# A change to a kernel

A Trainium2 kernel in raw Bass. Each change is traced through the code before it is run; then its result is given, and at the end why.

## The inputs

From the reference program:

~~~python
D_MODEL = 1024
BATCH = 1
SEQ = 256
DEPTH = 2
SB_HEAD_DIM = 64
SB_HEADS = D_MODEL // 128
SB_WIDTH = SB_HEADS * SB_HEAD_DIM
SB_BLOCK = 128
SSM_GROUP = 16
SSM_WIDTH = D_MODEL // 4
SSM_GROUPS = SSM_WIDTH // SSM_GROUP
SSM_STATE = 64
SSM_DT_MIN = 1e-3
SSM_DT_MAX = 1e-1
SSM_MAX_RE = -1e-4
CONV_WIDTH = D_MODEL // 4
CONV_K = 3
N_BRANCH = 3
IN_SIZES = (SB_WIDTH, SB_WIDTH, SB_WIDTH, SSM_WIDTH, CONV_WIDTH, CONV_WIDTH, CONV_WIDTH, N_BRANCH * D_MODEL)
IN_COLS = sum(IN_SIZES)
IN_SPLITS = [sum(IN_SIZES[:i + 1]) for i in range(len(IN_SIZES) - 1)]
FF_DIM = 7 * D_MODEL // 2
N_EXPERTS = 8
TOP_K = 2
N_DENSE = (DEPTH + 1) // 2
N_MOE = DEPTH // 2
EPS = 1e-6
kernel_name = 'hybrid_sb_s5_shortconv_moe_trunk'
~~~

The reference program's inputs, by name, type and shape:

~~~text
x: float32 [1, 256, 1024]
norm_mix: float32 [2, 1024]
w_in: float32 [2, 1024, 5632]
ssm_lambda_re: float32 [2, 16, 64]
ssm_lambda_im: float32 [2, 16, 64]
ssm_log_dt: float32 [2, 16]
ssm_b_re: float32 [2, 16, 64, 16]
ssm_b_im: float32 [2, 16, 64, 16]
ssm_c_re: float32 [2, 16, 16, 64]
ssm_c_im: float32 [2, 16, 16, 64]
ssm_d: float32 [2, 256]
ssm_w_glu: float32 [2, 256, 256]
conv_w: float32 [2, 3, 256]
w_br_a: float32 [2, 512, 1024]
w_br_b: float32 [2, 256, 1024]
w_br_c: float32 [2, 256, 1024]
w_out: float32 [2, 1024, 1024]
norm_ffn: float32 [2, 1024]
dense_w_gate: float32 [1, 1024, 3584]
dense_w_up: float32 [1, 1024, 3584]
dense_w_down: float32 [1, 3584, 1024]
moe_w_router: float32 [1, 1024, 8]
moe_w_gate: float32 [1, 8, 1024, 3584]
moe_w_up: float32 [1, 8, 1024, 3584]
moe_w_down: float32 [1, 8, 3584, 1024]
final_norm: float32 [1024]
~~~

## The kernel

This version passes the check below. Parts that the changes do not touch are left out, as marked.

~~~python
import math
import concourse.bass as bass
from concourse import mybir
from contextlib import ExitStack
def trunk_kernel(nc, x, gain_mix, w_in, lam_re, lam_im, log_dt, b_re, b_im, c_re, c_im, ssm_d, w_glu,
                 conv_w, w_br_a, w_br_b, w_br_c, w_out, gain_ffn, dense_gate, dense_up, dense_down,
                 w_router, moe_gate, moe_up, moe_down, gain_final, out):
    F32 = mybir.dt.float32
    F32R = mybir.dt.float32r
    I32 = mybir.dt.int32
    ALU = mybir.AluOpType
    ACT = mybir.ActivationFunctionType
    AX = mybir.AxisListType
    P = 128
    L = x.shape[0]
    D = x.shape[1]
    DEPTH = w_in.shape[0]
    KT = D // P
    TT = L // P
# ... lines 20 to 25 left out
    HB = 4
# ... lines 27 to 36 left out
    NE = w_router.shape[2]
    SLOTS = 96
    ROUNDS = -(-L // SLOTS)
    CAND = ROUNDS * NE
# ... lines 41 to 56 left out
    for c in range(NCH):
        EXPERT += [f"G{2 * c}", f"G{2 * c + 1}", f"U{2 * c}", f"U{2 * c + 1}"]
        EXPERT += [f"D{2 * c - 2}", f"D{2 * c - 1}"] if c else []
    EXPERT += [f"D{NHC - 2}", f"D{NHC - 1}"]
# ... lines 61 to 69 left out
    def mixer_source(l, name):
# ... lines 71 to 75 left out
        if name[0] == "g":
            return cols(w_in[l], GATE0 + GATE_OF[name[1]] * D + UC * n)
# ... lines 78 to 91 left out
    for t in range(2 * KT):
# ... lines 93 to 95 left out
        if t == 2:
            STEPS.append(("z", 1))
        if t == 3:
# ... lines 99 to 105 stand in the diff
        if t in BU_AFTER:
            STEPS.append(("bu", BU_AFTER.index(t)))
        if t == 14:
# ... lines 109 to 114 left out
    for l in range(DEPTH):
# ... lines 116 to 120 left out
    GROUPS += [("router", 0)] + [("tok", t) for t in range(4 * TT)] + [("rank", 0)]
# ... lines 122 to 132 left out
    class Group:
        def __init__(self, key, item=None):
            n = INDEX[key] if item is None else ITEM0 + ITEM_INDEX[key]
            self.n = n
            self.bank = n % WB
            self.done = n + 1 if item is None else item * IG + (n + 1)
    ctx = ExitStack()
    with ctx:
        def sb(name, shape, dt=F32):
            return ctx.enter_context(nc.sbuf_tensor(name, shape, dt))
        def sem(name):
            return ctx.enter_context(nc.semaphore(name))
# ... lines 145 to 158 left out
        slot_no = sb("slot_no", [P, SLOTS])
# ... lines 160 to 165 left out
        wr = sb("wr", [P, KT, NE])
# ... lines 167 to 180 left out
        AW = L + P
        attn = carve(HB * AW).rearrange("p (h n) -> p h n", n=AW)
# ... lines 183 to 196 left out
        xnT = merged
        x_in = arena[:, 0:TT * D].rearrange("p (t n) -> p t n", n=D)
# ... lines 199 to 209 left out
        h_tok = carve(TT * D).rearrange("p (t n) -> p t n", n=D)
        xn_tok = carve(TT * D).rearrange("p (t n) -> p t n", n=D)
        y_tok = carve(D)
        pick = carve(TT * SLOTS).rearrange("p (t n) -> p t n", n=SLOTS)
        wpick = carve(TT * SLOTS).rearrange("p (t n) -> p t n", n=SLOTS)
        combine = carve(L)
        g_row = carve(D)
        rank_c = carve(TT * CAND).rearrange("p (t n) -> p t n", n=CAND)
        wgt_c = carve(TT * CAND).rearrange("p (t n) -> p t n", n=CAND)
        logits = carve(TT * NE).rearrange("p (t n) -> p t n", n=NE)
        mask1 = carve(TT * NE).rearrange("p (t n) -> p t n", n=NE)
        mask2 = carve(TT * NE).rearrange("p (t n) -> p t n", n=NE)
        chosen = carve(TT * NE).rearrange("p (t n) -> p t n", n=NE)
        rest = carve(TT * NE).rearrange("p (t n) -> p t n", n=NE)
        order = carve(TT * NE).rearrange("p (t n) -> p t n", n=NE)
        stat = carve(TT * 8).rearrange("p (t n) -> p t n", n=8)
        XC = CAND - NE
# ... lines 227 to 230 left out
        counts = carve(NE)
        listf = carve(CAND + 2)
        neg_rank = carve((TT + 1) * NE).rearrange("p (t n) -> p t n", n=NE)
        sumsq = carve(TT)
        assert at[0] <= MERGED_AT
        out_tile = xn_tok
        items = sb("items", [P, CAND + 2], I32)
        acc = ctx.enter_context(nc.psum_tensor("acc", [P, 4, 512], F32))
        ssm_y = ctx.enter_context(nc.psum_tensor("ssm_y", [P, CT, L], F32))
        work = ctx.enter_context(nc.psum_tensor("work", [P, WB, 512], F32))
        attn_z = acc[:, :, 0:AW]
        slot_full = [sem(f"slot_full{n}") for n in range(RING)]
        work_done = sem("work_done")
        x_loaded = sem("x_loaded")
        params_loaded = sem("params_loaded")
        ssm_loaded = sem("ssm_loaded")
        glu_loaded = sem("glu_loaded")
        wr_loaded = sem("wr_loaded")
        row_loaded = sem("row_loaded")
        consts_made = sem("consts_made")
# ... lines 251 to 253 left out
        xn_ready = sem("xn_ready")
# ... lines 255 to 259 left out
        stay_ready = sem("stay_ready")
        stay_masked = sem("stay_masked")
        tail_done = sem("tail_done")
        w_ready = sem("w_ready")
        w_masked = sem("w_masked")
# ... lines 265 to 302 left out
        xe_hi_ready = sem("xe_hi_ready")
        logits_ready = sem("logits_ready")
        chosen_ready = sem("chosen_ready")
# ... lines 306 to 311 stand in the diff
        y_ready = sem("y_ready")
        rms_read = sem("rms_read")
        conv_u_ready = sem("conv_u_ready")
# ... lines 315 to 318 left out
        expd_ready = sem("expd_ready")
        h_tok_ready = sem("h_tok_ready")
        sumsq_ready = sem("sumsq_ready")
        final_rstd = sem("final_rstd")
        rows_ready = sem("rows_ready")
        out_stored = sem("out_stored")
# ... lines 325 to 329 left out
        IN_BANKS = KT * TT // 4
        H_MIXED = [IN_BANKS, IN_BANKS + KT + 4]
# ... lines 332 to 334 left out
        def reader(key, item=None):
            kind = key[0]
            if item is not None:
                t = key[1]
                return {"g": (esilu_ready, item * NCH + (t + 1)),
# ... lines 340 to 342 left out
                        "comb": (h_tok_ready, item * 2 * TT + (2 * TT + t + 1))}[kind]
# ... lines 344 to 351 left out
            if kind == "tok":
                return (tok_ready, key[1] + 1) if key[1] < 2 * TT else (h_tok_ready, key[1] - 2 * TT + 1)
# ... lines 354 to 364 left out
        PARAMS = 2 + 2 + 2 * DEPTH + 2
        HALF = KT // 2
        def unit_view(flat, name, expert=False):
            n = D if name[0] == "D" or name[:2] == "br" else CW2 if expert else UC
            return flat.rearrange("p (k n) -> p k n", n=n)
        def used_up(l, name):
            n = int(name[-1]) if name[0] not in "GUD" else int(name[1:])
            if name[0] == "D":
# ... lines 373 to 380 left out
        def item_used_up(name, i):
            n = int(name[1:])
            if name[0] == "D":
# ... lines 384 to 401 left out
        class ItemSplitter(Splitter):
            def __init__(self, split):
                self.split, self.next = split, FIRST
            def upto(self, name):
# ... lines 406 to 412 stand in the diff
                if name in ("gC0", "gB0"):
                    if name == "gB0":
                        sp.wait_ge(work_done, Group((l, "gC", KT - 1)).done)
                    elif l:
                        sp.wait_ge(work_done, Group((l - 1, "gB", KT - 1)).done)
                    w = w_br_c[l] if name == "gC0" else w_br_b[l]
                    sp.dma_start(unit_view(br_slot[:, :], "br"), rows(w)).then_inc(br_full, 16)
                if n >= RING:
                    old_l, old = STREAM[n - RING]
                    if old[:2] == "br":
                        sp.wait_ge(work_done, Group((old_l, "g" + old[2], KT - 1)).done)
                    else:
                        sp.wait_ge(lo_ready, SPLIT.index((old_l, old)) + 1)
                if name[0] in "GUD":
                    c = int(name[1:])
                    src = {"G": dense_gate, "U": dense_up, "D": dense_down}[name[0]][0]
                    src = rows(src[UC * c:UC * c + UC, :]) if name[0] == "D" else cols(src, UC * c)
                else:
                    src = mixer_source(l, name)
                sp.dma_start(unit_view(ring[:, n % RING, :], name), src).then_inc(slot_full[n % RING], 16)
            def expert(i, e, units=IU):
                for j, name in enumerate(EXPERT[:units]):
                    n = int(name[1:])
                    src = {"G": moe_gate, "U": moe_up, "D": moe_down}[name[0]]
                    w = src[0, bass.ds(e, 1), :, :].rearrange("a k n -> (a k) n")
                    if name[0] == "D":
                        w = w[UC * n:UC * n + UC, :]
                    else:
                        w = w[(n % 2) * (D // 2):(n % 2 + 1) * (D // 2), (n // 2) * CW2:(n // 2 + 1) * CW2]
                    sp.wait_ge(lo_ready, i * IU + (S0 + j - RING + 1))
                    sp.dma_start(unit_view(raw_unit(j, i), name, True), rows(w))\
                        .then_inc(slot_full[(len(STREAM) + j) % RING], 16)
            with sp.Fori(0, NE) as i:
                expert(i, i)
            sp.wait_ge(items_ready, 1)
            n_items = sp.value_load(items[0:1, CAND + 1:CAND + 2], min_val=NE, max_val=CAND)
            with sp.If(n_items > NE):
                with sp.Fori(NE, n_items) as i:
# ... lines 451 to 459 stand in the diff
                n = g.n - WB
                if item is None:
# ... lines 462 to 465 left out
                else:
                    t = ITEM_GROUPS[n - ITEM0 + IG][1]
                    pe.wait_ge(h_tok_ready, item * 2 * TT + (t + 1))
# ... lines 469 to 483 left out
            def x_tile(k, tokens=slice(0, L)):
                return (slice(0, P), k, tokens)
            def await_x(event, k):
                pe.wait_ge(xs_ready, event * KT + k + 1)
            def accumulate(out_ap, pairs, start=True, stop=True, shared=False):
                for n, (a, b) in enumerate(pairs):
                    last = nc.tensor.matmul(out_ap, a, b, start=start and n == 0,
                                            stop=stop and n == len(pairs) - 1, skip_group_check=shared)
                return last
            def sum_squares(l, part):
                g = Group(("rms", l, part))
                bank = begin(g)
                for k in range(KT):
                    pe.wait_ge(sq_ready, (2 * l + part) * KT + k + 1)
                    last = nc.tensor.matmul(bank[:, 0:L], neg_ones[:, :], xnT[:, k, :], start=k == 0,
# ... lines 499 to 506 stand in the diff
                    k, tt = (4 * t + q) // TT, (4 * t + q) % TT
                    last = nc.tensor.transpose(bank[:, q * P:q * P + P], x_in[:, tt, k * P:k * P + P],
                                               ident[:, :])
                last.then_inc(work_done, 1)
            for l in range(DEPTH):
                sum_squares(l, 0)
                for kind, t in STEPS:
# ... lines 514 to 517 left out
                    if kind in ("q", "k", "u", "h", "b", "c"):
                        w = weights(l, f"{kind}{t}")
                        for k in range(KT):
                            if kind == "q" and t == 0:
                                await_x(3 * l, k)
                            for q in range(2):
                                pairs = three(w, x_parts, x_tile(k, slice(q * P, q * P + P)), x_tile(k))
                                last = accumulate(bank[:, q * L:q * L + L], pairs, start=k == 0 and q == 0,
                                                  stop=k == KT - 1, shared=True)
                        last.then_inc(work_done, 1)
                    elif kind == "v":
                        w = weights(l, f"v{t}")
                        for tt in range(TT):
                            pairs = []
                            for k in range(KT):
                                pairs += three(x_parts, w, x_tile(k, slice(tt * P, tt * P + P)), x_tile(k))
                            last = accumulate(bank[:, tt * UC:tt * UC + UC], pairs)
                        last.then_inc(work_done, 1)
                    elif kind == "z":
# ... lines 537 to 540 left out
                        for n in range(HB):
                            h = t * HB + n
                            r = slice(DH * (h % 2), DH * (h % 2) + DH)
# ... lines 544 to 548 left out
                    elif kind == "tail":
                        pe.wait_ge(stay_masked, 2 * l + t + 1)
# ... lines 551 to 556 left out
                    elif kind == "attend":
                        pe.wait_ge(w_masked, 2 * l + t + 1)
# ... lines 559 to 600 left out
                    elif kind[0] == "g":
# ... lines 602 to 625 left out
                        accumulate(bank[:, L:2 * L], pairs).then_inc(work_done, 1)
                    elif kind == "wo":
                        w = weights(l, f"wo{t // 2}")
                        for k in range(KT):
                            if t == 0:
                                await_x(3 * l + 1, k)
                            last = accumulate(bank[:, 0:L],
                                              three(w, x_parts, x_tile(k, slice((t % 2) * P, (t % 2) * P + P)),
# ... lines 634 to 638 left out
                def dense_down_product(c):
                    w = weights(0, f"D{c}")
                    pe.wait_ge(hid_split, (c + 1) * FT)
                    for f in range(FT):
                        for n in range(KT):
                            pairs = three(w, [h_parts[:, c % 2, q, f, :] for q in range(2)],
                                          (slice(0, P), f, slice(n * P, n * P + P)), slice(0, P))
                            last = accumulate(acc[:, n // 2, (n % 2) * L:(n % 2) * L + L], pairs,
                                              start=c == 0 and f == 0 and n % 2 == 0,
                                              stop=c == NHC - 1 and f == FT - 1, shared=True)
                    last.then_inc(down_done, 1)
                for c in range(NHC):
                    for q, name in enumerate((f"G{c}", f"U{c}")):
# ... lines 652 to 657 left out
                        for k, f in order_kf:
                            if c == 0 and q == 0 and f == 0:
                                await_x(2, k)
                            last = accumulate(banks[f][:, q * L:q * L + L],
                                              three(w, x_parts, x_tile(k, slice(f * P, f * P + P)), x_tile(k)),
                                              start=k == 0, stop=k == KT - 1)
                            if q == 1 and k == KT - 1:
                                last.then_inc(work_done, 1)
                        if q == 0:
                            last.then_inc(half_done, 1)
# ... lines 668 to 679 stand in the diff
                src = xnT if t < 2 * TT else hT
                tt, half = (t % (2 * TT)) // 2, t % 2
                for q in range(4):
                    last = nc.tensor.transpose(bank[:, q * P:q * P + P],
                                               src[:, half * 4 + q, tt * P:tt * P + P], ident[:, :])
# ... lines 685 to 687 left out
            for t in range(TT):
                pairs = [(neg_ones[:, :], chosen[:, s, :]) for s in range(t)]
                accumulate(bank[:, t * NE:t * NE + NE], pairs + [(neg_incl[:, :], rest[:, t, :]),
                                                                 (neg_ones[:, :], chosen[:, t, :])])
            accumulate(bank[:, TT * NE:TT * NE + NE], [(neg_ones[:, :], chosen[:, t, :]) for t in range(TT)])\
                .then_inc(work_done, 1)
            def gather(key, item, half):
                bank = begin(Group((key, half), item), item)
                for q in range(HALF):
                    d = (half * HALF + q) * P
                    last = accumulate(bank[:, q * SLOTS:q * SLOTS + SLOTS],
                                      [(xn_tok[:, t, d:d + P], pick[:, t, :]) for t in range(TT)])
                last.then_inc(work_done, 1)
            pe.wait_ge(tok_ready, 2 * TT)
            pe.wait_ge(pick_ready, 1)
            for half in range(2):
                gather("gather0", None, half)
            pe.wait_ge(items_ready, 1)
            n_items = pe.value_load(items[0:1, CAND + 1:CAND + 2], min_val=NE, max_val=CAND)
# ... lines 707 to 712 stand in the diff
                def project(kind, c):
                    bank = begin(Group((kind, c), i), i)
                    for half in range(2):
                        w = item_weights(f"{kind.upper()}{2 * c + half}", i)
                        for k in range(HALF):
                            pairs = three(xe_parts, w, (slice(0, P), half * HALF + k, slice(0, SLOTS)),
                                          (slice(0, P), k, slice(0, CW2)))
                            last = accumulate(bank[0:SLOTS, :], pairs, start=half == 0 and k == 0,
                                              stop=half == 1 and k == HALF - 1)
                        last.then_inc(work_done if half else half_done, 1)
# ... lines 723 to 729 left out
                def down(c):
                    pe.wait_ge(eh_ready, i * NCH + (c + 1))
                    for n in range(2):
                        w = item_weights(f"D{2 * c + n}", i)
                        for f in range(FT):
                            for half in range(2):
                                pairs = three(eh_parts, w, (slice(0, P), n * FT + f, slice(0, SLOTS)),
                                              (slice(0, P), f, slice(half * 512, half * 512 + 512)))
                                last = accumulate(acc[0:SLOTS, half, :], pairs,
                                                  start=c == 0 and n == 0 and f == 0,
                                                  stop=c == NCH - 1 and n == 1 and f == FT - 1, shared=True)
# ... lines 741 to 750 left out
                pe.wait_ge(pick_ready, i + 2)
# ... lines 752 to 756 left out
                for t in range(2 * TT):
                    bank = begin(Group(("comb", t), i), i)
                    half, tt = t // TT, t % TT
                    if tt == 0:
                        pe.wait_ge(y_ready, i * 2 + (half + 1))
# ... lines 762 to 765 left out
        def _(act):
            chain = [0]
            def link(ins):
                chain[0] += 1
                ins.then_inc(act_chain, 1)
                act.wait_ge(act_chain, chain[0])
            def arrived(g):
                act.wait_ge(work_done, g.done)
                return work[:, g.bank, :]
# ... lines 775 to 784 left out
            act.dma_start(wr[:, :, :], rows(w_router[0])).then_inc(wr_loaded, 16)
# ... lines 786 to 793 left out
            def x_high(event, src, source, value):
                for k in range(KT):
                    act.wait_ge(source, value(k))
                    nc.scalar.activation(x_parts[0][:, k, :], src[:, k, :], ACT.Copy).then_inc(xs_hi_ready, 1)
            def squares(l, part):
                for k in range(KT):
# ... lines 800 to 803 left out
                    nc.scalar.activation(xnT[:, k, :], hT[:, k, :], ACT.Square).then_inc(sq_ready, 1)
# ... lines 805 to 824 left out
            for l in range(DEPTH):
# ... lines 826 to 829 left out
                for kind, t in STEPS:
# ... lines 831 to 835 left out
                    if kind == "q":
                        bank = arrived(Group((l, kind, t)))
                        nc.scalar.activation(qT[:, 2 * t:2 * t + 2, :].rearrange("p t n -> p (t n)"), bank[:, :],
                                             ACT.Copy, scale=SCALE).then_inc(q_ready, 1)
# ... lines 840 to 855 left out
                    elif kind == "tail":
                        act.wait_ge(tail_done, 2 * l + t + 1)
                        nc.scalar.activation(attn[:, :, :], attn_z, ACT.Exp).then_inc(w_ready, 1)
# ... lines 859 to 876 left out
                if l == 0:
                    x_high(2, xnT, xn_ready, lambda k: KT + k + 1)
                    def hidden_high(n):
# ... lines 880 to 883 left out
                        nc.scalar.activation(h_parts[:, c % 2, 0, f, :], hid[:, n % 2, :], ACT.Copy)\
                            .then_inc(hid_hi_ready, 1)
                    for c in range(NHC):
# ... lines 887 to 890 left out
                        for n in range(c * FT, c * FT + FT):
                            if n > c * FT:
                                hidden_high(n - 1)
                            bank = arrived(Group(("dense", n)))
# ... lines 895 to 897 left out
                        if c:
                            splits.upto(0, f"D{c - 1}")
                    hidden_high(DENSE_TILES - 1)
                    splits.upto(0, f"D{NHC - 1}")
            def split_first(j):
# ... lines 903 to 905 left out
                nc.scalar.activation(parts[:, (S0 + j) % PARTS, 0, :], ring[:, n % RING, :], ACT.Copy)\
# ... lines 907 to 909 left out
            act.dma_start(g_row, gain_final[0:1, :].to_broadcast([P, D])).then_inc(row_loaded, 16)
            for t in range(2 * TT):
# ... lines 912 to 917 stand in the diff
                bank = arrived(Group((key, half), item))
                nc.scalar.activation(xe_parts[0][:, half * HALF:half * HALF + HALF, :]
                                     .rearrange("p t n -> p (t n)"), bank[:, 0:HALF * SLOTS], ACT.Copy)\
                    .then_inc(xe_hi_ready, 1)
            for half in range(2):
                move_tokens("gather0", None, half)
            act.wait_ge(items_ready, 1)
            n_items = act.value_load(items[0:1, CAND + 1:CAND + 2], min_val=NE, max_val=CAND)
            def chunk_high(c, i):
                bank = arrived(Group(("t", c), i))
                nc.scalar.activation(eh_parts[0].rearrange("p t n -> p (t n)"), bank[:, 0:HT * SLOTS], ACT.Copy)\
                    .then_inc(eh_hi_ready, 1)
            act.preload_act_table(ACT.Silu)
            with act.Fori(0, n_items) as i:
                def split_item(j):
# ... lines 933 to 938 left out
                    nc.scalar.activation(parts[:, (S0 + j) % PARTS, 0, :], ring[:, n % RING, :], ACT.Copy)\
                        .then_inc(hi_ready, 1)
                splits = ItemSplitter(split_item)
                for c in range(NCH):
                    splits.upto(f"G{2 * c}")
                    splits.upto(f"G{2 * c + 1}")
                    bank = arrived(Group(("g", c), i))
# ... lines 946 to 950 left out
                    if c == 1:
                        act.wait_ge(wpick_turned, i + 1)
                        nc.scalar.activation(combine[0:SLOTS, :], acc[0:SLOTS, 2, 0:L], ACT.Copy)\
# ... lines 954 to 956 left out
                    if c:
                        splits.upto(f"D{2 * c - 2}")
# ... lines 959 to 964 left out
                for half in range(2):
                    nc.scalar.activation(y_tok[0:SLOTS, half * 512:half * 512 + 512], acc[0:SLOTS, half, :],
                                         ACT.Copy).then_inc(y_ready, 1)
            act.preload_act_table_set("natural_log_exp_and_others")
            act.wait_ge(h_tok_ready, n_items * 2 * TT + 2 * TT)
# ... lines 970 to 976 left out
        def _(dve):
            chain = [0]
            def link(ins):
                chain[0] += 1
                ins.then_inc(dve_chain, 1)
                dve.wait_ge(dve_chain, chain[0])
            def arrived(g):
                dve.wait_ge(work_done, g.done)
                return work[:, g.bank, :]
            tt, ts, stt = nc.vector.tensor_tensor, nc.vector.tensor_scalar, nc.vector.scalar_tensor_tensor
# ... lines 987 to 1000 left out
            def normalise(l, part):
# ... lines 1002 to 1005 left out
                for k in range(KT + 1):
                    if k < KT:
                        stt(xnT[:, k, :], hT[:, k, :], gains[:, n, k:k + 1], rstd[:, :], ALU.mult, ALU.mult)\
                            .then_inc(xn_ready, 1)
# ... lines 1010 to 1028 left out
            ts(upright, upright, -1.0, math.pi / 2, ALU.mult, ALU.add).then_inc(angle_ready, 1)
# ... lines 1030 to 1047 left out
            for l in range(DEPTH):
                if l:
                    normalise(l, 0)
                for kind, t in STEPS:
# ... lines 1052 to 1068 left out
                    elif kind == "softplus":
                        dve.wait_ge(log_ready, 2 * l + t + 1)
                        stt(attn[:, :, :], attn_z, 0.0, attn[:, :, :], ALU.max, ALU.add).then_inc(stay_ready, 1)
# ... lines 1072 to 1089 left out
                    elif kind == "bu":
# ... lines 1091 to 1105 left out
                        for s in (s_re, s_im):
                            nc.vector.tensor_tensor_scan(s, step, s, 0.0, ALU.mult, ALU.add).then_inc(scanned, 1)
# ... lines 1108 to 1129 left out
                    elif kind == "wo":
                        bank = arrived(Group((l, kind, t)))
                        tt(hT[:, t, :], hT[:, t, :], bank[:, 0:L], ALU.add).then_inc(h_ready, 1)
                normalise(l, 1)
                if l == 0:
# ... lines 1135 to 1139 left out
                    for c in range(NHC):
# ... lines 1141 to 1144 left out
                        for n in range(c * FT, c * FT + FT):
                            if n > c * FT:
                                hidden_rest(n - 1)
                            bank = arrived(Group(("dense", n)))
# ... lines 1149 to 1153 left out
                        if c:
                            splits.upto(0, f"D{c - 1}")
                    hidden_rest(DENSE_TILES - 1)
                    splits.upto(0, f"D{NHC - 1}")
                    dve.wait_ge(down_done, NHC)
                    for b in range(4):
                        tt(hT[:, 2 * b:2 * b + 2, :].rearrange("p t n -> p (t n)"),
                           hT[:, 2 * b:2 * b + 2, :].rearrange("p t n -> p (t n)"), acc[:, b, :], ALU.add)\
# ... lines 1162 to 1168 left out
            bank = arrived(Group(("router", 0)))
            nc.vector.tensor_copy(logits[:, :, :].rearrange("p t n -> p (t n)"), bank[:, 0:TT * NE])\
                .then_inc(logits_ready, 1)
            dve.wait_ge(logits_ready, 1)
            for t in range(TT):
                link(nc.vector.max(stat[:, t, :], logits[:, t, :]))
                link(ts(order[:, t, :], slot_no[:, 0:NE], -1.0, float(NE), ALU.mult, ALU.add))
            for t in range(TT):
                link(stt(mask1[:, t, :], logits[:, t, :], stat[:, t, 0:1], order[:, t, :], ALU.is_equal, ALU.mult))
                link(nc.vector.reduce_max(stat[:, t, 7:8], mask1[:, t, :], AX.X))
                link(ts(mask1[:, t, :], mask1[:, t, :], stat[:, t, 7:8], None, ALU.is_equal))
                link(stt(mask2[:, t, :], logits[:, t, :], stat[:, t, 1:2], order[:, t, :], ALU.is_equal, ALU.mult))
                link(ts(chosen[:, t, :], mask1[:, t, :], -1.0, 1.0, ALU.mult, ALU.add))
                link(tt(mask2[:, t, :], mask2[:, t, :], chosen[:, t, :], ALU.mult))
                link(nc.vector.reduce_max(stat[:, t, 7:8], mask2[:, t, :], AX.X))
                link(ts(mask2[:, t, :], mask2[:, t, :], stat[:, t, 7:8], None, ALU.is_equal))
# ... lines 1185 to 1203 stand in the diff
            dve.wait_ge(rank_read, 1)
            link(stt(order[:, :, :], neg_rank[:, 0:TT, :], -1.0, rest[:, :, :], ALU.add, ALU.mult))
            for r in range(ROUNDS):
# ... lines 1207 to 1216 stand in the diff
            link(nc.vector.tensor_tensor_scan(place, active, active, 0.0, ALU.add, ALU.max))
            link(tt(value, active, slot_no[:, NE:CAND], ALU.mult))
            link(tt(grid[:, :, :], place.unsqueeze(1).to_broadcast([P, XC, XC]),
                    slot_no[:, 1:XC + 1].unsqueeze(2).to_broadcast([P, XC, XC]), ALU.is_equal))
            link(tt(grid[:, :, :], grid[:, :, :], value.unsqueeze(1).to_broadcast([P, XC, XC]), ALU.mult))
            link(nc.vector.reduce_sum(listf[:, NE:CAND], grid[:, :, :], AX.X))
            link(nc.vector.tensor_copy(listf[:, 0:NE], slot_no[:, 0:NE]))
            link(ts(listf[:, CAND:CAND + 1], slot_no[:, 0:1], 0.0, None, ALU.mult))
            link(ts(listf[:, CAND + 1:CAND + 2], place[:, XC - 1:XC], float(NE), None, ALU.add))
            nc.vector.tensor_copy(items[:, :], listf).then_inc(items_ready, 1)
            def token_rests(key, item, half):
                bank = work[:, Group((key, half), item).bank, 0:HALF * SLOTS]
                dve.wait_ge(xe_hi_ready, half + 1 if item is None else item * 2 + (3 + half))
                cut = slice(half * HALF, half * HALF + HALF)
# ... lines 1231 to 1233 left out
            def chunk_rest(c, i):
                bank = work[:, Group(("t", c), i).bank, 0:HT * SLOTS]
                dve.wait_ge(eh_hi_ready, i * NCH + (c + 1))
                tt(eh_parts[1].rearrange("p t n -> p (t n)"), bank,
# ... lines 1238 to 1243 stand in the diff
                splits = ItemSplitter(lambda j: split_any(j, i))
                for c in range(NCH):
                    splits.upto(f"G{2 * c}")
# ... lines 1247 to 1251 left out
                    bank = arrived(Group(("u", c), i))
                    dve.wait_ge(esilu_ready, i * NCH + (c + 1))
                    tt(erow[0:SLOTS, :], esilu[0:SLOTS, :], bank[0:SLOTS, :], ALU.mult).then_inc(erow_ready, 1)
                    if c == 1:
# ... lines 1256 to 1261 stand in the diff
                token_rests("gather", i, 0)
                chunk_rest(NCH - 1, i)
                token_rests("gather", i, 1)
                splits.upto_first(IU + FIRST)
                dve.wait_ge(h_tok_ready, i * 2 * TT + 2 * TT)
                for t in range(2 * TT):
                    bank = arrived(Group(("comb", t), i))
                    h = h_tok[:, t % TT, (t // TT) * 512:(t // TT) * 512 + 512]
                    tt(h, h, bank[:, :], ALU.add).then_inc(h_tok_ready, 1)
            dve.wait_ge(final_rstd, 1)
            dve.wait_ge(row_loaded, 16)
            for t in range(TT):
                stt(out_tile[:, t, :], h_tok[:, t, :], sumsq[:, t:t + 1], g_row, ALU.mult, ALU.mult)\
                    .then_inc(rows_ready, 1)
        @block.gpsimd
        def _(pool):
            chain = [0]
            def link(ins):
                chain[0] += 1
                ins.then_inc(pool_chain, 1)
                pool.wait_ge(pool_chain, chain[0])
            tt, ts = nc.gpsimd.tensor_tensor, nc.gpsimd.tensor_scalar
            link(nc.gpsimd.memset(ident[:, :], 0.0))
            nc.gpsimd.affine_select(out=ident[:, :], in_=ident[:, :], compare_op=ALU.not_equal, fill=1.0, base=0,
                                    pattern=[[-1, P]], channel_multiplier=1).then_inc(consts_made, 1)
            link(nc.gpsimd.memset(neg_incl[:, :], -1.0))
            nc.gpsimd.affine_select(out=neg_incl[:, :], in_=neg_incl[:, :], compare_op=ALU.is_ge, fill=0.0,
                                    base=0, pattern=[[-1, P]], channel_multiplier=1).then_inc(consts_made, 1)
            link(nc.gpsimd.memset(bias[:, 0:1], EPS))
            link(nc.gpsimd.memset(bias[:, 1:2], 1.0))
            link(nc.gpsimd.memset(uconv[:, :, 0:2], 0.0))
            nc.gpsimd.memset(neg_ones[:, :], -1.0).then_inc(consts_made, 1)
# ... lines 1294 to 1299 stand in the diff
                    pool.wait_ge(work_done, Group((l - 1, "glu", 0)).done)
                js = slice(l * SJ, l * SJ + SJ)
                for c, (b_src, c_src) in enumerate(((b_re, c_re), (b_im, c_im))):
# ... lines 1303 to 1318 left out
                for par in range(2):
                    r = slice(par * P // 2, par * P // 2 + P // 2)
                    hs = slice(par * GH, par * GH + GH)
                    for c, op in ((0, ALU.subtract), (1, ALU.add)):
                        dst = bbp[r, c, :].rearrange("p (j h) -> p j h", h=2 * GH)[:, :, hs]
                        link(tt(dst, m[2 * c][r], m[2 * c + 1][r], op))
                    link(ts(cblk[r, 0, :, hs], craw[r, 0, :, :], 1.0, None, ALU.mult))
                    link(ts(cblk[r, 1, :, hs], craw[r, 1, :, :], -1.0, None, ALU.mult))
# ... lines 1327 to 1330 left out
                nc.gpsimd.tensor_copy(ps, sin1[:, js]).then_inc(c_ready, 1)
                pool.wait_ge(c_ready, l + 1)
# ... lines 1333 to 1338 stand in the diff
                    tmp = rtmp[:, :, :].rearrange("p t n -> p (t n)")[:, 0:SJ * n].rearrange("p (j n) -> p j n", n=n)
                    tt(cosT[:, :, new], cosT[:, :, old], bc, ALU.mult)
# ... lines 1341 to 1344 left out
                    last = tt(sinT[:, :, new], sinT[:, :, new], tmp, ALU.add)
# ... lines 1346 to 1354 left out
                    link(tt(ps, p4, p4, ALU.add))
            for l in range(DEPTH):
# ... lines 1357 to 1381 stand in the diff
                        tt(rtmp[:, 0, :], s_re, cosT[:, t, :], ALU.mult)
                        tt(rtmp[:, 1, :], s_im, sinT[:, t, :], ALU.mult)
# ... lines 1384 to 1386 left out
                        tt(s_im, rtmp[:, 2, :], rtmp[:, 3, :], ALU.add).then_inc(states_ready, 1)
# ... lines 1388 to 1424 left out
~~~

## The check

Each version is built for the chip and then run in the instruction-level simulator with its race detector on. The run must end, and the outputs must be finite and agree with the reference within bounds. A version can fail by a data race, a semaphore race, a deadlock, NaN or inf, wrong values, a read of memory that it has not written, or a refusal by the build. The simulator fills memory that was never written with NaN and refuses most reads of bytes that still belong to an earlier tile. The race detector takes semaphore waits and drains, with what follows from them, as order. Queue order serves between TensorE's matmuls and transposes, except in the row-tile case below; on another engine it does not order a compute instruction's write after an earlier compute instruction's read, whatever the distance. It also counts as data races, when nothing orders them, two engines on one PSUM bank and 32-partition quadrant, reads included; two matmuls from different row tiles of one tiling mode into one bank and quadrant; and two Pool instructions in which different Q7 cores both read or both write the same 16 partitions, the cores being counted from each operand's start partition. A wait on an engine's compute instruction covers its earlier compute instructions. Most reads of SBUF or PSUM bytes last written under another tensor's name are refused, padding included.

## Change 1, to the kernel above

~~~diff
--- before.py
+++ after.py
@@ -99,7 +99,7 @@
             STEPS.append(("softplus", 1))
         if t == 4:
             STEPS.append(("tail", 1))
-        if t == 6:
+        if t == KT - 1:
             STEPS.append(("attend", 1))
         if t in YS_AFTER:
             STEPS.append(("ys", YS_AFTER.index(t)))
@@ -306,6 +306,7 @@
         tok_ready = sem("tok_ready")
         items_ready = sem("items_ready")
         pick_ready = sem("pick_ready")
+        wpick_ready = sem("wpick_ready")
         wpick_turned = sem("wpick_turned")
         combine_ready = sem("combine_ready")
         xe_ready = sem("xe_ready")
@@ -406,7 +407,9 @@
                 self.upto_first(min(EXPERT.index(name) + AHEAD, IU))
         @block.sync
         def _(sp):
-            sp.dma_start(x_in[:, :, :], x.rearrange("(t p) d -> p t d", p=P)).then_inc(x_loaded, 16)
+            for half in range(2):
+                dh = slice(half * D // 2, (half + 1) * D // 2)
+                sp.dma_start(x_in[:, :, dh], x[:, dh].rearrange("(t p) d -> p t d", p=P)).then_inc(x_loaded, 16)
             for n, (l, name) in enumerate(STREAM):
                 if n == 1:
                     sp.wait_ge(params_loaded, 16 * PARAMS)
@@ -451,9 +454,10 @@
                     c = sp.value_load(items[0:1, bass.ds(i, 1)], min_val=0, max_val=CAND - 1)
                     expert(i, c % NE)
             expert(n_items, 0, FIRST)
-            sp.wait_ge(rows_ready, TT)
-            sp.dma_start(out.rearrange("(t p) d -> p t d", p=P), out_tile[:, :, :]).then_inc(out_stored, 16)
-            sp.wait_ge(out_stored, 16)
+            for t in range(TT):
+                sp.wait_ge(rows_ready, t + 1)
+                sp.dma_start(out[t * P:t * P + P, :], out_tile[:, t, :]).then_inc(out_stored, 16)
+            sp.wait_ge(out_stored, 16 * TT)
         @block.tensor
         def _(pe):
             def begin(g, item=None):
@@ -499,8 +503,9 @@
                                             stop=k == KT - 1)
                 last.then_inc(work_done, 1)
             pe.wait_ge(consts_made, 4)
-            pe.wait_ge(x_loaded, 16)
             for t in range(KT * TT // 4):
+                if t in (0, KT * TT // 8):
+                    pe.wait_ge(x_loaded, 16 if t == 0 else 32)
                 g = Group(("in", t))
                 bank = begin(g)
                 for q in range(4):
@@ -668,12 +673,13 @@
                     if c:
                         dense_down_product(c - 1)
                 dense_down_product(NHC - 1)
-            pe.wait_ge(xn_ready, 2 * DEPTH * KT)
             bank = begin(Group(("router", 0)))
             pe.wait_ge(wr_loaded, 16)
-            for t in range(TT):
-                last = accumulate(bank[:, t * NE:t * NE + NE], [(xnT[:, k, t * P:t * P + P], wr[:, k, :])
-                                                                for k in range(KT)])
+            for k in range(KT):
+                pe.wait_ge(xn_ready, (2 * DEPTH - 1) * KT + k + 1)
+                for t in range(TT):
+                    last = accumulate(bank[:, t * NE:t * NE + NE], [(xnT[:, k, t * P:t * P + P], wr[:, k, :])],
+                                      start=k == 0 and t == 0, stop=k == KT - 1, shared=True)
             last.then_inc(work_done, 1)
             for t in range(4 * TT):
                 bank = begin(Group(("tok", t)))
@@ -707,6 +713,7 @@
             with pe.Fori(0, n_items) as i:
                 pe.wait_ge(xe_ready, i * 2 + 2)
                 def turn_weights():
+                    pe.wait_ge(wpick_ready, i + 1)
                     for t in range(TT):
                         last = nc.tensor.transpose(acc[0:SLOTS, 2, t * P:t * P + P], wpick[:, t, :], ident[:, :])
                     last.then_inc(wpick_turned, 1)
@@ -912,6 +919,10 @@
                 bank = arrived(Group(("tok", t)))
                 nc.scalar.activation(xn_tok[:, t // 2, (t % 2) * 512:(t % 2) * 512 + 512], bank[:, :], ACT.Copy)\
                     .then_inc(tok_ready, 1)
+            for t in range(2 * TT):
+                bank = arrived(Group(("tok", 2 * TT + t)))
+                nc.scalar.activation(h_tok[:, t // 2, (t % 2) * 512:(t % 2) * 512 + 512], bank[:, :], ACT.Copy)\
+                    .then_inc(h_tok_ready, 1)
             act.wait_ge(diff_ready, 1)
             nc.scalar.activation(stat[:, :, 3:4], stat[:, :, 2:3], ACT.Exp).then_inc(expd_ready, 1)
             def move_tokens(key, item, half):
@@ -1185,19 +1196,6 @@
                 link(tt(chosen[:, t, :], mask1[:, t, :], mask2[:, t, :], ALU.add))
             ts(rest[:, :, :], chosen[:, :, :], -1.0, None, ALU.mult).then_inc(chosen_ready, 1)
             tt(stat[:, :, 2:3], stat[:, :, 1:2], stat[:, :, 0:1], ALU.subtract).then_inc(diff_ready, 1)
-            for t in range(2 * TT):
-                bank = arrived(Group(("tok", 2 * TT + t)))
-                nc.vector.tensor_copy(h_tok[:, t // 2, (t % 2) * 512:(t % 2) * 512 + 512], bank[:, :])\
-                    .then_inc(h_tok_ready, 1)
-            dve.wait_ge(expd_ready, 1)
-            link(ts(stat[:, :, 4:5], stat[:, :, 3:4], 1.0, None, ALU.add))
-            link(nc.vector.reciprocal(stat[:, :, 5:6], stat[:, :, 4:5]))
-            link(tt(stat[:, :, 6:7], stat[:, :, 3:4], stat[:, :, 5:6], ALU.mult))
-            for t in range(TT):
-                link(ts(mask1[:, t, :], mask1[:, t, :], stat[:, t, 5:6], None, ALU.mult))
-                for r in range(ROUNDS):
-                    link(stt(wgt_c[:, t, r * NE:r * NE + NE], mask2[:, t, :], stat[:, t, 6:7], mask1[:, t, :],
-                             ALU.mult, ALU.add))
             bank = arrived(Group(("rank", 0)))
             nc.vector.tensor_copy(neg_rank[:, :, :].rearrange("p t n -> p (t n)"), bank[:, 0:(TT + 1) * NE])\
                 .then_inc(rank_read, 1)
@@ -1207,10 +1205,13 @@
                 link(ts(rank_c[:, :, r * NE:r * NE + NE], order[:, :, :], -1.0 - SLOTS * r, None, ALU.add))
             def build_pick(c):
                 for t in range(TT):
-                    ts(pick[:, t, :], slot_no[:, :], rank_c[:, t, c], None, ALU.is_equal)
+                    last = ts(pick[:, t, :], slot_no[:, :], rank_c[:, t, c], None, ALU.is_equal)
+                last.then_inc(pick_ready, 1)
+            def build_wpick(c):
+                for t in range(TT):
                     last = ts(wpick[:, t, :], slot_no[:, :], rank_c[:, t, c], wgt_c[:, t, c], ALU.is_equal,
                               ALU.mult)
-                last.then_inc(pick_ready, 1)
+                last.then_inc(wpick_ready, 1)
             build_pick(slice(0, 1))
             for r in range(1, ROUNDS):
                 link(ts(active[:, (r - 1) * NE:r * NE], neg_rank[:, TT, :], float(-SLOTS * r), None, ALU.is_lt))
@@ -1238,6 +1239,16 @@
                    eh_parts[0].rearrange("p t n -> p (t n)").bitcast(F32), ALU.subtract).then_inc(eh_ready, 1)
             for half in range(2):
                 token_rests("gather0", None, half)
+            dve.wait_ge(expd_ready, 1)
+            link(ts(stat[:, :, 4:5], stat[:, :, 3:4], 1.0, None, ALU.add))
+            link(nc.vector.reciprocal(stat[:, :, 5:6], stat[:, :, 4:5]))
+            link(tt(stat[:, :, 6:7], stat[:, :, 3:4], stat[:, :, 5:6], ALU.mult))
+            for t in range(TT):
+                link(ts(mask1[:, t, :], mask1[:, t, :], stat[:, t, 5:6], None, ALU.mult))
+                for r in range(ROUNDS):
+                    link(stt(wgt_c[:, t, r * NE:r * NE + NE], mask2[:, t, :], stat[:, t, 6:7], mask1[:, t, :],
+                             ALU.mult, ALU.add))
+            build_wpick(slice(0, 1))
             dve.wait_ge(items_ready, 1)
             n_items = dve.value_load(items[0:1, CAND + 1:CAND + 2], min_val=NE, max_val=CAND)
             with dve.Fori(0, n_items) as i:
@@ -1256,6 +1267,7 @@
                         dve.wait_ge(wpick_turned, i + 1)
                         cand = dve.value_load(items[0:1, bass.ds(i + 1, 1)], min_val=0, max_val=CAND - 1)
                         build_pick(bass.ds(cand, 1))
+                        build_wpick(bass.ds(cand, 1))
                     if c:
                         splits.upto(f"D{2 * c - 2}")
                         splits.upto(f"D{2 * c - 1}")
@@ -1294,6 +1306,16 @@
             numbers = vtmp[:, 0, 0:SLOTS].bitcast(I32)
             link(nc.gpsimd.iota(numbers, pattern=[[1, SLOTS]], base=0, channel_multiplier=0))
             nc.gpsimd.tensor_copy(slot_no[:, :], numbers).then_inc(consts_made, 1)
+            def mask(ready, number, masked):
+                pool.wait_ge(ready, number)
+                for lo in (0, L):
+                    blk = attn[:, :, lo:lo + P]
+                    last = nc.gpsimd.affine_select(out=blk, in_=blk, compare_op=ALU.is_gt, fill=0.0,
+                                                   base=0, pattern=[[0, HB], [1, P]],
+                                                   channel_multiplier=-1)
+                    if lo == 0:
+                        link(last)
+                last.then_inc(masked, 1)
             def ssm_parameters(l):
                 if l:
                     pool.wait_ge(states_used, l * SJ)
@@ -1333,6 +1355,8 @@
                 pool.wait_ge(bbp_ready, l + 1)
                 n = 1
                 while n < L:
+                    if l == 0 and 2 * n == L:
+                        mask(stay_ready, 1, stay_masked)
                     old, new = slice(0, n), slice(n, 2 * n)
                     bc = pc.unsqueeze(2).to_broadcast([P, SJ, n])
                     bs = ps.unsqueeze(2).to_broadcast([P, SJ, n])
@@ -1357,25 +1381,10 @@
                 ssm_parameters(l)
                 for kind, t in STEPS:
                     if kind == "softplus":
-                        pool.wait_ge(stay_ready, 2 * l + t + 1)
-                        for lo in (0, L):
-                            blk = attn[:, :, lo:lo + P]
-                            last = nc.gpsimd.affine_select(out=blk, in_=blk, compare_op=ALU.is_gt, fill=0.0,
-                                                           base=0, pattern=[[0, HB], [1, P]],
-                                                           channel_multiplier=-1)
-                            if lo == 0:
-                                link(last)
-                        last.then_inc(stay_masked, 1)
+                        if (l, t) != (0, 0):
+                            mask(stay_ready, 2 * l + t + 1, stay_masked)
                     elif kind == "tail":
-                        pool.wait_ge(w_ready, 2 * l + t + 1)
-                        for lo in (0, L):
-                            blk = attn[:, :, lo:lo + P]
-                            last = nc.gpsimd.affine_select(out=blk, in_=blk, compare_op=ALU.is_gt, fill=0.0,
-                                                           base=0, pattern=[[0, HB], [1, P]],
-                                                           channel_multiplier=-1)
-                            if lo == 0:
-                                link(last)
-                        last.then_inc(w_masked, 1)
+                        mask(w_ready, 2 * l + t + 1, w_masked)
                     elif kind == "bu":
                         pool.wait_ge(scanned, 2 * (l * SJ + t + 1))
                         s_re, s_im = sring[:, t % 4, 0, :], sring[:, t % 4, 1, :]
~~~

### Trace

1. The diff, hunk by hunk.
- `STEPS`: attend 1 moves from t == 6 to t == 7 (KT = 8).
- New semaphore `wpick_ready`.
- SP loads `x_in` with two column-half DMAs, each adding 16 to `x_loaded`.
- SP stores `out` by row tile: `rows_ready` t + 1, `out_stored` up to 32.
- PE waits on `x_loaded` at 16 for t = 0 and at 32 for t = 2.
- The router runs k outermost, with `xn_ready` per k and one shared accumulation bank.
- `turn_weights` waits on `wpick_ready`.
- ACT takes the `h_tok` evacuations from DVE.
- DVE: weights move behind `token_rests("gather0")`; `build_pick` splits off `build_wpick`, in three places.
- Pool: `mask` helper; layer 0's first stay mask moves into `ssm_parameters(0)`.

2. Attend at 7. The step list is traversed by PE, ACT, DVE and Pool from one `STEPS`, so their program order stays common. The group indices are built in omitted lines. `attn` for t = 1 stays after tail 1 at t = 4, and attend still waits on `w_masked`. Nothing printed breaks; the omitted lines decide the rest.

3. Input load, shapes. D = 1024, so half 0 gives dh = 0:512 and half 1 gives 512:1024. Both sides are [128, 2, 512], with a contiguous last dimension. Transposes for t = 0 read k = 0, 1; t = 1 reads k = 2, 3; t = 2 = KT * TT // 8 reads k = 4, 5. The columns of k = 0..3 end at 512, so the data split matches the two waits.

4. Input load, counts. SP issues both DMAs back to back: `sp.dma_start(x_in[:, :, dh], ...).then_inc(x_loaded, 16)`, with no wait between. Both are therefore in flight on one semaphore. PE then does `pe.wait_ge(x_loaded, 16 if t == 0 else 32)`. Question: does the value 16 mean half 0 has landed? The Trainium skill's DMA page says that a DMA's engines finish independently, each adding 1, that completion is not FIFO per issuing engine, and that with two DMAs on one semaphore a wait for the first's count can be filled by the second's early completions. For instance, 12 increments from half 0 and 4 from half 1 make 16 while 4 engines of half 0 are still writing. Treated as whole completions, half 1's 16 alone also meets the wait.

5. Could something else order the halves? Both are on SP, but sharing a queue gives no completion order by the same page, and no wait stands between the two DMAs. The old wait had a single DMA behind it. `params_loaded` is awaited at its full `16 * PARAMS`, and ring loads have one semaphore per slot, so those do not resemble this. The wait at 32 is sound, being the total. The wait at 16 can be met by different increments, and this is present on every schedule: a semaphore race. Its consequence would be the t = 0 transposes reading unlanded columns.

6. Output. `stt(out_tile[:, t, :]...)` increments `rows_ready` once per t, and SP waits 1 then 2 before storing tiles 0 and 1. Two DMAs share `out_stored`, but the only wait is for 32, the full sum. It closes there.

7. Router. `xn_ready` counts 8 per normalise. The last of the four needs 24 + k + 1, running 25 to 32, and `(2 * DEPTH - 1) * KT` = 24. In the bank, start is set only for k = 0, t = 0. By the PSUM page that clears the whole 2 KiB bank over all four quadrants, so t = 1's first matmul overwrites its own columns 8:16, and later k add. TensorE issue order keeps the first start ahead. All is consistent, with `shared=True` skipping the group check.

8. `h_tok` on ACT. ACT writes tok groups 4..7 after `arrived`, each adding 1 to `h_tok_ready`, total 4 = 2 * TT. `reader` expects key[1] - 4 + 1, i.e. 1..4, and the counts match. DVE later adds into `h_tok` after `dve.wait_ge(h_tok_ready, i * 2 * TT + 2 * TT)`, 4 for i = 0, so ACT's writes are ordered before it. PSUM reads move from DVE to ACT; bank reuse waits on the same semaphore. A cycle? ACT needs only PE's tok groups before `diff_ready`, and DVE signals `diff_ready` without needing `h_tok`. None appears.

9. Pick and wpick. `build_pick` for item 0 increments `pick_ready` to 1, now before the weights; `rank_c` is linked. PE's gather0 needs `pick_ready` 1 and `tok_ready` 4. DVE then runs `token_rests("gather0")`, waits on `expd_ready`, builds `wgt_c` with links, and `build_wpick` makes `wpick_ready` 1. PE's item 0 turn waits i + 1 = 1. In item i, DVE waits `wpick_turned` i + 1 before rewriting both buffers, then raises `pick_ready` to i + 2 and `wpick_ready` to i + 2; item i + 1's turn waits i + 2. The last trip's candidate index i + 1 is unchanged. Reads of `pick` by the earlier gather precede that turn on PE, so the wait covers them.

10. Does the delayed weight block collide? `mask1` and `mask2` have no writer between their old and new places. `stat` column 3 is written by ACT and awaited through `expd_ready`. `pe.wait_ge(wpick_ready, ...)` needs DVE past gather0 rests, which PE issued earlier. No cycle.

11. Pool mask. With L = 256, n = 128 triggers `mask(stay_ready, 1, stay_masked)` once, for l = 0. The helper awaits the same count, works blocks 0:128 and 256:384, and links between them. The later softplus (0, 0) is skipped, so `stay_masked` still totals one per softplus. Question: can DVE reach softplus 0 without the tables Pool now finishes later? DVE's softplus waits on `log_ready` 1; the place of softplus 0 and the first bu (`BU_AFTER`) are in omitted lines, and so is the layout that would show `attn` against `rtmp`. No cycle is visible in the printed part.

12. Weighing. The certain fault is the first consumer wait on `x_loaded`: 16 on a semaphore two unordered DMAs increment. It is met first, before any other changed code, on every schedule. The Pool mask move is the only other open place and rests on unseen lines. The forecast is a failure by a semaphore race at the input load.

Verdict before the run: it fails with a semaphore race (chance of passing: 6 in 100).

### Result

The version failed with a semaphore race.

~~~text
SemaphoreRace: PE (I-861) waits for semaphore $108 x_loaded >= 16, which can be met by SP (I-52) (incremented it to 16) and also by SP (I-53) (incremented it to 32): on hardware the wait may pass after either.
~~~

## Trying a fix

Steps 4 and 5 found this fault. The PE wait for `x_loaded >= 16` (I-861) counts either half's DMA, I-52 or I-53, as the message says. A repair must give each half its own count. The `out_stored` pair from step 6 needs nothing, since its only wait is for the sum.

~~~diff
--- before.py
+++ after.py
@@ -243,4 +243,5 @@
         work_done = sem("work_done")
         x_loaded = sem("x_loaded")
+        x_rest_loaded = sem("x_rest_loaded")
         params_loaded = sem("params_loaded")
         ssm_loaded = sem("ssm_loaded")
@@ -408,7 +409,7 @@
         @block.sync
         def _(sp):
-            for half in range(2):
+            for half, landed in enumerate((x_loaded, x_rest_loaded)):
                 dh = slice(half * D // 2, (half + 1) * D // 2)
-                sp.dma_start(x_in[:, :, dh], x[:, dh].rearrange("(t p) d -> p t d", p=P)).then_inc(x_loaded, 16)
+                sp.dma_start(x_in[:, :, dh], x[:, dh].rearrange("(t p) d -> p t d", p=P)).then_inc(landed, 16)
             for n, (l, name) in enumerate(STREAM):
                 if n == 1:
@@ -506,5 +507,5 @@
             for t in range(KT * TT // 4):
                 if t in (0, KT * TT // 8):
-                    pe.wait_ge(x_loaded, 16 if t == 0 else 32)
+                    pe.wait_ge(x_loaded if t == 0 else x_rest_loaded, 16)
                 g = Group(("in", t))
                 bank = begin(g)
~~~

Each input wait now asks for 16 on a semaphore that one DMA raises, so no other increment can meet it. Groups 0 and 1 read only columns below 512, and group 2 waits for the rest. One more semaphore is taken, and a left-out user of `x_loaded` would see only the first half. The larger risk is a hidden second fault, chiefly the Pool mask moved into `ssm_parameters(0)`, whose step order and storage are partly left out. A pass is likely. Chance of passing: 84 in 100.

The patched version passed the check.

The pass confirms that a separate count for each half removes the race, and that no second fault shows in this check; the patched version was not run on a chip. It cures the fault with no added order: groups 0 and 1 still start without waiting for the second half. Nothing of the change is given up except the shared count. The sentence "A repair must give each half its own count" is too strict: one wait for 32 on the shared `x_loaded` before group 0 would also remove the race, but it would hold groups 0 and 1 for the second half. That variant was not run. The doubt about the Pool mask did not come true.

## Why change 1 failed

The deciding rule is the one in the message: a wait must not be reachable through an increment other than the one it is meant to count, unless order rules that out. The Trainium skill's DMA page gives the hardware ground, since order on a queue is not order of completion. Before the change one DMA loaded all of `x_in`, so 16 was its whole count.

A chip is exposed too: by that page, the transposes of t = 0 and t = 1 could read columns that have not landed. That outcome was not run.

The trace in hindsight. The forecast was right, and by the right cause: step 4 decided it, with step 5 ruling out any other order and confirming 32 as the sound total. Step 12 is false where it says "The Pool mask move is the only other open place": step 2 had also left the move of attend 1 from 6 to 7 to omitted lines. Steps 2 and 11 rested on left-out lines. The patched version keeps the attend move, the Pool mask move, the router's shared bank, the `h_tok` evacuations on ACT, the pick and wpick split, and the two stores on `out_stored` with one wait at 32, so the result settles those doubts for this check. It settles nothing about the chip.

To carry over. When several DMAs share a semaphore, as when one DMA is split into parts, check every wait below the full total: with the parts in flight together it does not identify which part landed, whereas a single wait for the whole sum does cover all of them.
